# A change to a kernel

A Trainium2 kernel in raw Bass. Each change is traced through the code before it is run; then its result is given, and at the end why.

## The inputs

From the reference program:

~~~python
D_MODEL = 1024
BATCH = 1
SEQ = 256
DEPTH = 2
HEAD_DIM = 64
N_HEADS = D_MODEL // HEAD_DIM
N_MIXERS = 4
GROUP_HEADS = N_HEADS // N_MIXERS
GROUP_WIDTH = GROUP_HEADS * HEAD_DIM
D_FF = 4 * D_MODEL
NORM_EPS = 1e-6
Q_BLOCK = 128
NEG_INF = -1e30
FORCE = 1e30
TINY = 1e-30
N_BUCKETS = 32
MAX_DISTANCE = 128
N_BIAS_HEADS = 3 * GROUP_HEADS
MOBA_BLOCK = 256
MOBA_TOPK = 3
MOBA_Q_CHUNK = 64
NSA_KV_DIM = HEAD_DIM
CMP_LEN = 32
CMP_STRIDE = 16
CMP_HIDDEN = 256
SLC_LEN = 64
SLC_TOPN = 4
WINDOW = 512
DIFF_HALF = HEAD_DIM // 2
SPLIT_SIZES = ((GROUP_WIDTH,) * 3
               + (GROUP_WIDTH,) * 3
               + (GROUP_WIDTH,)
               + (NSA_KV_DIM,) * 6
               + (3 * GROUP_HEADS,)
               + (GROUP_WIDTH,) * 3)
D_IN = sum(SPLIT_SIZES)
GRID_W = 64
CTX_LEN = 256
N_MIXERS_2 = 3
CHUNK = 64
EPS = 1e-6
ALPHA = (2 * DEPTH) ** 0.25
BETA = (8 * DEPTH) ** -0.25
M_INNER = 2 * D_MODEL
M_HEADS = 4
M_DV = M_INNER // M_HEADS
M_DQK = M_DV // 2
def setup_inputs(seed=0):
    out = dict(first_inputs(seed))
    for name, value in second_inputs(seed + 1).items():
        if name != "x":
            out[name + "_2"] = value
    return out
def setup_inputs(seed=0):
    import zlib
    import numpy as np
    out = dict(_drawn_inputs(seed))
    spreads = {}
    factors = {'cmp_pos_k': 8.0,
     'cmp_pos_v': 3.117,
     'diff_lambda': 3.555,
     'ada_b_2': 5.054,
     'ffn_conv_b_2': 8.0,
     'm_conv_b_2': 8.0,
     'm_w_gates_2': 3.162,
     'm_norm_g_2': 8.0,
     'a_w_dq_2': 8.0,
     'a_q_norm_2': 8.0,
     'a_w_uq_2': 8.0,
     'a_w_dkv_2': 3.552,
     'a_kv_norm_2': 8.0,
     'a_w_out_2': 3.721}
    for name, (base, spread) in spreads.items():
        noise = np.random.default_rng([zlib.crc32(name.encode()), seed]).standard_normal(out[name].shape)
        drawn = base * np.exp(spread * noise) if base else spread * noise
        out[name] = jnp.asarray(drawn.astype(out[name].dtype))
    for name, factor in factors.items():
        out[name] = (out[name] * factor).astype(out[name].dtype)
    return out
~~~

## The kernel

This version passes the check below. Parts that the changes do not touch are left out, as marked.

~~~python
import math
from contextlib import ExitStack
import numpy as np
import concourse.bass as bass
from concourse import mybir
P = 128
F32 = mybir.dt.float32
ALU = mybir.AluOpType
ACT = mybir.ActivationFunctionType
AX = mybir.AxisListType.X
D = 1024
KD = D // P
T = 256
T2 = 2 * T
LAT = T
DEPTH = 2
EPS = 1e-6
NEG = -1e30
HD = 64
CMP_N = 15
SLOT = 2048
R = 2
BANKS = 8
SIDE = 4
CMP_W = 4
ADA_W = 24
SIDE_W = CMP_W + ADA_W
ALPHA = (2 * DEPTH) ** 0.25
NFF = 22
MIXER = 61 * 512 + 256
MH = 4
MK = 16
AH = 8
A_SCALE = 192 ** -0.5
OFF = (0, 512, 1024, 1280)
T_AT = (0, 0, T, T)
class Plan:
    def __init__(self):
        self.at, self.n = {}, 0
    def add(self, name, count=1):
        self.at[name] = self.n
        self.n += count
    def __call__(self, name, i=0):
        return self.at[name] + i
# ... lines 45 to 61 left out
UNITS = units()
NU = len(UNITS)
FR = mybir.dt.float32r
# ... lines 65 to 97 left out
def consts_layout():
    p = Plan()
    p.add("ident", 128)
    p.add("ones", 128)
    p.add("rope", 256)
    p.add("tri", 256)
    p.add("pick", 127)
    return p
PAR = params_layout()
PAR1 = params1_layout()
CON = consts_layout()
class Group:
    def __init__(self, name, tickets, K, T_, src, natural=False, fresh=None):
        self.fresh = fresh
        self.name, self.tickets, self.K, self.T, self.src, self.natural = name, tickets, K, T_, src, natural
        across = tickets // (T_ // P) * 4 if natural else tickets
        self.kc = next(c for c in (8, 4, 2) if c * across <= SLOT // P)
        self.slots = -(-K // self.kc)
class Stream:
    def __init__(self):
        self.w, self.g, self.split, self.q = {}, {}, [], 0
        self.n, self.chunks, self.raised = 0, [], 0
        self.cell, self.held = 0, [None] * 4
    def direct(self, name, count=1):
        self.w[name] = self.n
        self.n += count
    def group(self, *a, **kw):
        g = Group(*a, **kw)
        self.g[g.name] = g
        g.w0, g.s0, g.q0 = self.n, len(self.split), self.q
        self.w[g.name] = self.n
        self.n += g.slots
        self.q += g.K
        for j in range(g.slots):
            self.split.append((g.w0 + j, g.q0 + min(g.K, (j + 1) * g.kc) - 1))
        for k in range(g.K):
            self.raised += k < g.K - 1
# ... lines 135 to 138 left out
            for c in mine:
                self.held[c] = g.q0 + k
            self.chunks.append((g, k, self.raised, self.cell, before))
            self.cell = (self.cell + cells) % 4
# ... lines 143 to 175 left out
def ticket_plan():
# ... lines 177 to 179 left out
    for l in range(DEPTH):
# ... lines 181 to 187 left out
        n.add(("vc", l))
        for i in range(NU + 3):
            if i < NU:
                n.add(("S", l, i))
            if i <= ADA_W:
                n.add(("ada", l, i))
            if 0 <= i - 2 < NU:
                n.add(("PT", l, i - 2))
            if 0 <= i - 3 < NU and UNITS[i - 3]["first"]:
                n.add(("O", l, i - 3))
            elif 0 <= i - 3 < NU:
                n.at[("O", l, i - 3)] = n.at[("O", l, i - 4)]
        n.add(("dfn", l))
# ... lines 201 to 254 left out
ST = stream_plan()
N = ticket_plan()
def W(name, i=0):
    return ST.w[name] + i
def G(*name):
    return ST.g[name if len(name) > 1 else name[0]]
class Count:
    def __init__(self):
        self.n = {}
    def __call__(self, sem, more=1):
        self.n[id(sem)] = self.n.get(id(sem), 0) + more
        return self.n[id(sem)]
def build(nc, tokens, stream, side, params, params1, consts, onehot, out, scratch):
    with ExitStack() as ctx:
        def sb(name, shape):
            return ctx.enter_context(nc.sbuf_tensor(name, shape, F32))
        def sem(name):
            return ctx.enter_context(nc.semaphore(name))
        bank = [ctx.enter_context(nc.psum_tensor(f"bank{i}", [P, 512], F32)) for i in range(BANKS)]
        ring = sb("ring", [P, R, SLOT])
        ws = ctx.enter_context(nc.sbuf_tensor("ws", [P, 2, 2, SLOT], FR))
        xs = ctx.enter_context(nc.sbuf_tensor("xs", [P, 2, 4 * T], FR))
# ... lines 277 to 284 left out
        bank_free = [sem(f"bank_free{i}") for i in range(BANKS)]
# ... lines 286 to 294 left out
        def region(off, shape):
            n = int(np.prod(shape))
            ap = arena[:, off:off + n]
            if len(shape) == 2:
                ap = ap.rearrange("p (a b) -> p a b", a=shape[0])
            if len(shape) == 3:
                ap = ap.rearrange("p (a b c) -> p a b c", a=shape[0], b=shape[1])
            return ap
        def par_at(name, i=0, n=1):
            return par[:, PAR(name, i):PAR(name, i) + n]
        def con_at(name, n):
            return con[:, CON(name):CON(name) + n]
# ... lines 307 to 309 left out
        for name, n in (("qk", 16 * T), ("x2", 2 * T), ("x3", 512), ("vn", 6 * T), ("vsw", 280), ("mixed", KD * T),
                        ("act", 32 * T), ("bias", 12 * 384), ("cbias", 128), ("hid", 64), ("hrow", 4 * 128), ("hidg", 64), ("lamp", 64), ("kc", 32), ("vc", 64),
                        ("s", 3 * 384), ("t", 4 * 384), ("pt", 2 * 384), ("st", 8 * NU), ("lam", 64),
                        ("relu", 2 * 512), ("par1", PAR1.n)):
            o.add(name, n)
# ... lines 315 to 332 left out
        ptb = region(o("pt"), (2, 384))
        st = region(o("st"), (NU, 8))
        lam = region(o("lam"), (64,))
        xnat = region(o("act") + 4096, (4, D))
# ... lines 337 to 342 left out
        def par1_at(name, i=0, n=1):
            return par1[:, PAR1(name, i):PAR1(name, i) + n]
# ... lines 345 to 431 left out
        def ps(n, lo=0, hi=512):
            return bank[n % BANKS][:, lo:hi]
        def side_at(j):
            return (j + 1) % SIDE
        SRC = {"mixed": mixed, "act": act, "xm": xm, "xc": xc, "hs": hs, "ckv": ckv, "cq": cq, "aoT": aoT}
        def source(g, k):
            if g.src in ("h", "ffa"):
                return (hT if g.src == "h" else ffa)[:, k, T2 - g.T:]
            return SRC[g.src][:, k, :]
        def split_x(q, i):
            return xs[:, i, ST.chunks[q][3] * T:ST.chunks[q][3] * T + ST.chunks[q][0].T]
        def chunk_end(q):
            g, k, raised = ST.chunks[q][:3]
            if k < g.K - 1:
                return chunk_done, raised
            n = N(g.name) + g.tickets - 1
            return bank_full[n % BANKS], n // BANKS + 1
        def follows(s_):
            return s_ + 1 < len(ST.split) and ST.split[s_ + 1][0] == ST.split[s_][0] + 1
# ... lines 451 to 468 left out
            def load(w):
                sp.wait_ge(slot_done, w - R + 1)
                sp.dma_start(ring[:, w % R, :], stream[w]).then_inc(slot_full[w % R], 16)
            def load_span(first, end):
                with sp.Fori(0, (end - first) // R) as turn:
                    for i in range(R):
                        sp.wait_ge(slot_done, turn * R + (first + i - R + 1))
                        sp.dma_start(ring[:, (first + i) % R, :], stream[turn * R + (first + i)]
                                     ).then_inc(slot_full[(first + i) % R], 16)
                for w in range(end - (end - first) % R, end):
                    load(w)
            def load_side(l, j):
                n = N(("rms1", l)) if j < SIDE else N(("hid", l), j - SIDE) if j < SIDE + CMP_W else N(("ada", l, j - SIDE - CMP_W))
                sp.wait_ge(bank_full[n % BANKS], n // BANKS + 1)
                sp.dma_start(side_slots[:, side_at(j), :], side[SIDE_W * l + j]).then_inc(side_full[side_at(j)], 16)
# ... lines 484 to 501 left out
        def _(pe):
            seen = Count()
            mm = nc.tensor.matmul
            def slot(w, kc):
                n = SLOT // kc
                return ring[:, w % R, 0:kc * n].rearrange("p (k n) -> p k n", k=kc)
            def side_weights(l, j, kc):
                pe.wait_ge(side_full[side_at(j)], 16 * (SIDE_W // SIDE * l + j // SIDE + 1))
                return side_slots[:, side_at(j), :].rearrange("p (k n) -> p k n", k=kc)
            def linear(g, first=0, end=None):
                N0 = N(g.name)
                for k in range(first, g.K if end is None else end):
                    w, j, q = g.w0 + k // g.kc, k % g.kc, g.q0 + k
                    if j == 0:
                        pe.wait_ge(slot_done, w + 1)
# ... lines 517 to 538 left out
            def sum_squares(n, src, chunks, cols, stationary, by_chunk=False):
                if not by_chunk:
                    pe.wait_ge(sq_ready, seen(sq_ready))
                if n >= BANKS:
                    pe.wait_ge(bank_free[n % BANKS], n // BANKS)
                for k in range(chunks):
                    if by_chunk:
                        pe.wait_ge(sq_ready, seen(sq_ready))
                    ins = mm(ps(n, 0, cols), stationary, src(k), start=(k == 0), stop=(k == chunks - 1))
                ins.then_inc(bank_full[n % BANKS], 1)
# ... lines 549 to 564 left out
            for l in range(DEPTH):
# ... lines 566 to 601 left out
                for n in range(N(("vc", l)) - BANKS + 1, N(("vc", l)) + 1):
                    pe.wait_ge(bank_free[n % BANKS], n // BANKS + 1)
                for i in range(NU + 3):
                    if i < NU:
                        u, n = UNITS[i], N(("S", l, i))
                        lo, hi = u["r"], u["r"] + u["kk"]
# ... lines 608 to 617 left out
                    if i <= ADA_W:
# ... lines 619 to 634 left out
                        ins.then_inc(bank_full[n % BANKS], 1)
                    if 0 <= i - 2 < NU:
                        j = i - 2
                        u, n = UNITS[j], N(("PT", l, j))
# ... lines 639 to 649 left out
                        ins.then_inc(bank_full[n % BANKS], 1)
                    if 0 <= i - 3 < NU:
                        j = i - 3
                        u, n = UNITS[j], N(("O", l, j))
# ... lines 654 to 756 left out
            def layer_norm(i, lo, name):
                n = N(("mean", i))
                if n >= BANKS:
                    pe.wait_ge(bank_free[n % BANKS], n // BANKS)
                for k in range(KD):
                    pe.wait_ge(bank_free[N(name, k) % BANKS], N(name, k) // BANKS + 1)
                    ins = mm(ps(n, 0, T2 - lo), ones, xT[:, k, lo:], start=(k == 0), stop=(k == KD - 1))
                ins.then_inc(bank_full[n % BANKS], 1)
                sum_squares(N(("var", i)), lambda k: sq2[:, k, lo:], KD, T2 - lo, ones, True)
            def ffn(l):
                for i in range((NFF // 2, 6)[l]):
                    linear(G("ffn_in", l, i))
                linear(G("ffn_out", l))
# ... lines 770 to 828 left out
        def _(act_):
# ... lines 830 to 835 left out
            def weights_to(s_):
                while fed["w"] <= s_:
                    i = fed["w"]
                    w = ST.split[i][0]
                    act_.wait_ge(slot_full[w % R], 16 * (w // R + 1))
                    if i >= 2:
                        act_.wait_ge(*chunk_end(ST.split[i - 2][1]))
                    for half in range(2):
                        c = slice(half * SLOT // 2, (half + 1) * SLOT // 2)
                        do(ws[:, i % 2, 0, c], ring[:, w % R, c], ACT.Copy).then_inc(w_high, 1)
                    fed["w"] += 1
            def feed_to(q_):
                while fed["q"] <= q_:
                    q = fed["q"]
                    g, k, _, _, before = ST.chunks[q]
                    s_ = g.s0 + k // g.kc
                    weights_to(s_)
                    if g.src == "ffa":
                        act_.wait_ge(ffa_ready, NFF * g.name[1] + k + 1)
                    elif g.fresh is not None:
                        act_.wait_ge(h_ready, KD * g.fresh + k + 1)
                    if before is not None:
                        act_.wait_ge(*chunk_end(before))
                    do(split_x(q, 0), source(g, k), ACT.Copy).then_inc(x_high, 1)
                    fed["q"] += 1
                    if (k % g.kc == 1 or k == g.K - 1) and follows(s_):
                        weights_to(s_ + 1)
            def feed(g, more=0):
                feed_to(g.q0 + g.K - 1 + more)
            def squares(dst, src):
                do(dst, src, ACT.Square).then_inc(sq_ready, 1)
            def norm_squares(name):
                for k in range(KD):
                    if name:
                        act_.wait_ge(bank_free[N(name, k) % BANKS], N(name, k) // BANKS + 1)
                    squares(act[:, k, :], xT[:, k, LAT:])
            def rstd(n, cols, count):
                act_.wait_ge(bank_full[n % BANKS], n // BANKS + 1)
                do(stat[:, 1, 0:cols], ps(n, 0, cols), ACT.Ln, bias=eps[:, :], scale=1.0 / count).then_inc(bank_free[n % BANKS], 1)
                act_.wait_ge(bank_free[n % BANKS], n // BANKS + 1)
                do(stat[:, 0, 0:cols], stat[:, 1, 0:cols], ACT.Exp, scale=-0.5).then_inc(rstd_ready, 1)
            act_.wait_ge(bank_full[N("bias") % BANKS], N("bias") // BANKS + 1)
            do(relu[0:12, 0, :], bank[N("bias") % BANKS][0:12, :], ACT.Copy).then_inc(bank_free[N("bias") % BANKS], 1)
            for k in range(KD):
                act_.wait_ge(bank_full[N("xT", k) % BANKS], N("xT", k) // BANKS + 1)
                do(xT[:, k, :], ps(N("xT", k)), ACT.Copy).then_inc(bank_free[N("xT", k) % BANKS], 1)
            act_.wait_ge(bank_free[N("xT", KD - 1) % BANKS], N("xT", KD - 1) // BANKS + 1)
            do(cs[:, :], par_at("cond", 0, 16), ACT.Silu).then_inc(cs_ready, 1)
            for l in range(DEPTH):
                norm_squares(("down", l - 1) if l else None)
                rstd(N(("rms1", l)), T, D)
                act_.wait_ge(lam_sum, seen(lam_sum))
                do(lam[:, 2:4], lam[:, 0:2], ACT.Exp).then_inc(lam_exp, 1)
                for i in range(3):
                    g = G("proj", l, i)
                    feed(g, 1)
                    for p in range(g.tickets):
                        n = N(g.name) + p
                        act_.wait_ge(bank_full[n % BANKS], n // BANKS + 1)
                        piece = 8 * i + p
                        if piece < 16:
                            do(qk[:, piece, :], ps(n, 0, T), ACT.Copy).then_inc(bank_free[n % BANKS], 1)
                        else:
                            do(x2[0:64, piece - 16, :], bank[n % BANKS][0:64, 0:T], ACT.Copy)
                            do(x2[64:128, piece - 16, 0:T - 1], bank[n % BANKS][64:128, 1:T], ACT.Copy).then_inc(bank_free[n % BANKS], 1)
                feed(G("nat", l))
                for t in range(2):
                    n = N(("nat", l), 2 * t)
                    act_.wait_ge(bank_full[n % BANKS], n // BANKS + 1)
                    do(vn[:, 0:2, t, :], ps(n).rearrange("p (a b) -> p a b", a=2), ACT.Copy).then_inc(bank_free[n % BANKS], 1)
                    n += 1
                    act_.wait_ge(bank_full[n % BANKS], n // BANKS + 1)
                    do(vn[:, 2, t, :], ps(n, 0, T), ACT.Copy)
                    do(vsw[:, t, :], ps(n, T, T + 140), ACT.Copy).then_inc(bank_free[n % BANKS], 1)
                act_.wait_ge(bank_free[N(("nat", l), 1) % BANKS], N(("nat", l), 1) // BANKS + 1)
                act_.wait_ge(bank_free[N(("nat", l), 3) % BANKS], N(("nat", l), 3) // BANKS + 1)
                do(lam[:, 16:40].rearrange("p (a b) -> p a b", a=2), vsw[:, :, 128:140], ACT.Exp, scale=-1.0
                   ).then_inc(gate_exp, 1)
                for i in range(4):
                    act_.wait_ge(bank_free[N(("hidT", l)) % BANKS], N(("hidT", l)) // BANKS + 1)
                    do(hidg[:, i, :], hid[:, i, :], ACT.Gelu_apprx_tanh, bias=hid[:, i, 15:16]).then_inc(hid_ready, 1)
                n = N(("kc", l))
                act_.wait_ge(bank_full[n % BANKS], n // BANKS + 1)
                do(kcT, ps(n, 0, 16), ACT.Copy).then_inc(bank_free[n % BANKS], 1)
                n = N(("vc", l))
                act_.wait_ge(bank_full[n % BANKS], n // BANKS + 1)
                do(vc[0:16, :], bank[n % BANKS][0:16, 0:64], ACT.Copy).then_inc(bank_free[n % BANKS], 1)
                for i in range(NU + 3):
                    if i < NU:
                        u, s, t = UNITS[i], sbuf[:, i % 3, :], tbuf[:, i % 2, :]
                        act_.wait_ge(logits_ready, seen(logits_ready))
                        if u["kind"] == "sb":
                            do(t, s, ACT.Abs).then_inc(act_own, 1)
                            act_.wait_ge(act_own, own(act_own))
                            do(t, t, ACT.Exp, scale=-1.0).then_inc(act_own, 1)
                            act_.wait_ge(act_own, own(act_own))
                            do(t, t, ACT.Ln, bias=one[:, :]).then_inc(exp_ready, 1)
                        elif u["kind"] == "cmp":
                            do(s[:, 0:16], s[:, 0:16], ACT.Exp, bias=st[:, i, 0:1])
                            do(s[:, 16:32], s[:, 16:32], ACT.Exp, bias=st[:, i, 1:2]).then_inc(exp_ready, 1)
                        else:
                            do(s[:, 0:128], s[:, 0:128], ACT.Exp, bias=st[:, i, 0:1], accum_out=st[:, i, 2:3])
                            do(s[:, 128:384], s[:, 128:384], ACT.Exp, bias=st[:, i, 1:2],
                               accum_out=st[:, i, 3:4]).then_inc(exp_ready, 1)
                    if i < ADA_W:
                        n = N(("ada", l, i))
                        act_.wait_ge(bank_full[n % BANKS], n // BANKS + 1)
                        do(arow[:, i % 2, :], bank[n % BANKS][0:2, 0:T], ACT.Copy).then_inc(mod_rows, 1)
                    if 0 <= i - 1 < NU and UNITS[i - 1]["kind"] == "sb":
                        s = sbuf[:, (i - 1) % 3, :]
                        act_.wait_ge(arg_ready, seen(arg_ready))
                        do(s, s, ACT.Exp).then_inc(sb_ready, 1)
                    if 0 <= i - 2 < NU:
                        j = i - 2
                        n = N(("PT", l, j))
                        act_.wait_ge(bank_full[n % BANKS], n // BANKS + 1)
                        if UNITS[j]["kind"] == "cmp":
                            do(ptb[0:16, j % 2, 0:256], bank[n % BANKS][0:16, 0:256], ACT.Copy).then_inc(bank_free[n % BANKS], 1)
                        else:
                            do(ptb[:, j % 2, :], ps(n, 0, 384), ACT.Copy).then_inc(bank_free[n % BANKS], 1)
                    if 0 <= i - 3 < NU and UNITS[i - 3]["last"]:
                        u, n = UNITS[i - 3], N(("O", l, i - 3))
                        act_.wait_ge(bank_full[n % BANKS], n // BANKS + 1)
                        half = slice(u["row"], u["row"] + 64)
                        do(mixed[half, u["chunk"], :], bank[n % BANKS][half, 0:T], ACT.Copy).then_inc(bank_free[n % BANKS], 1)
                act_.wait_ge(bank_free[N(("O", l, NU - 1)) % BANKS], N(("O", l, NU - 1)) // BANKS + 1)
                squares(relu[:, 0, :].rearrange("p (a b) -> p a b", a=2), mixed[:, 6:8, :])
                rstd(N(("dfn", l)), 512, HD)
                act_.wait_ge(dfn_ready, l + 1)
                feed(G("out", l))
                norm_squares(("out", l))
                rstd(N(("rms2", l)), T, D)
                for i in range(4):
                    g = G("up", l, i)
                    feed(g, int(i < 3))
                    for p in range(8):
                        n = N(g.name) + p
                        act_.wait_ge(bank_full[n % BANKS], n // BANKS + 1)
                        if 8 * i + p >= 4:
                            act_.wait_ge(act_ready, seen(act_ready))
                        do(relu[:, (p % 4) // 2, (p % 2) * T:(p % 2 + 1) * T], ps(n, 0, T), ACT.Relu).then_inc(bank_free[n % BANKS], 1)
                act_.wait_ge(act_ready, seen(act_ready, 4))
                feed(G("down", l))
            norm_squares(("down", DEPTH - 1))
            rstd(N("rmsf"), T, D)
            def scale_residual(fresh, lo, half):
                act_.wait_ge(h_ready, KD * (fresh + 1))
                x = xT[:, half * KD // 2:(half + 1) * KD // 2, lo:]
                do(x, x, ACT.Copy, scale=ALPHA).then_inc(scaled_ready, 1)
            def centre_tap(dst, n, cols, w, b):
                return do(dst, ps(n, 0, cols), ACT.Identity, scale=w[:, 1:2], bias=b)
            for i in range(5):
                if i < 4:
                    nxt = G("m_up", i)
                for k in range(KD):
                    if i < 4:
                        feed_to(nxt.q0 + k)
                    if i and 1 <= k < 3:
                        for p in range(2 * k - 2, 2 * k):
                            j = 4 * (i - 1) + p
                            n = N(("m_up", i - 1), p)
                            act_.wait_ge(bank_full[n % BANKS], n // BANKS + 1)
                            if j >= 4:
                                act_.wait_ge(silu_ready, j - 3)
                            centre_tap(mqk[:, j % 4, :], n, T2, par_at("mconv_w", 3 * j, 3), par_at("mconv_b", j))
                            do(xm[:, j, :], ps(n), ACT.Copy).then_inc(bank_free[n % BANKS], 1)
                    if i and 2 <= k < 6:
                        j = 4 * (i - 1) + k - 2
                        act_.wait_ge(conv_ready, seen(conv_ready))
                        do(xc[:, j, :], mqk[:, j % 4, :], ACT.Silu).then_inc(silu_ready, 1)
                    if i == 1 and k >= 6:
                        scale_residual(4, 0, k - 6)
            act_.wait_ge(bank_free[N("m_gates") % BANKS], N("m_gates") // BANKS + 1)
            do(grow[64:128, 1, :], grow[64:128, 0, :], ACT.Abs).then_inc(act_own, 1)
            act_.wait_ge(act_own, own(act_own))
            do(grow[64:128, 1, :], grow[64:128, 1, :], ACT.Exp, scale=-1.0).then_inc(act_own, 1)
            act_.wait_ge(act_own, own(act_own))
            do(grow[64:128, 1, :], grow[64:128, 1, :], ACT.Ln, bias=one[64:128, :]).then_inc(lng_ready, 1)
            feed_to(G("m_v", 0).q0 + 9)
            act_.wait_ge(rows_ready, seen(rows_ready))
            do(rows[0:64, 1, :], rows[0:64, 1, :], ACT.Exp, scale=-1.0).then_inc(floor_ready, 1)
            for h in range(MH):
                feed(G("m_v", h), 2)
                for t in range(4):
                    n = N(("m_v", h), t)
                    act_.wait_ge(bank_full[n % BANKS], n // BANKS + 1)
                    do(mv[:, t, h * T2:(h + 1) * T2], ps(n), ACT.Copy).then_inc(bank_free[n % BANKS], 1)
                if h == 0:
                    n = N("m_aT")
                    act_.wait_ge(bank_full[n % BANKS], n // BANKS + 1)
                    do(aT.rearrange("p a b -> p (a b)"), ps(n, 0, 256), ACT.Copy).then_inc(bank_free[n % BANKS], 1)
            for h in range(MH):
                g = G("m_qk", h)
                feed_to(g.q0 + 5)
                if h:
                    rstd(N(("m_rms", h - 1)), T2, T2)
                for z, spans in enumerate((((0, 512), (640, 1280), (1408, 1536)), ((0, 128), (256, 1152), (1280, 1536)))):
                    feed_to(g.q0 + 5 + 5 * z)
                    act_.wait_ge(D_ready, seen(D_ready))
                    for lo, hi in spans:
                        ins = do(mP[:, z, lo:hi], mP[:, z, lo:hi], ACT.Exp, scale=-1.0)
                    ins.then_inc(E_ready, 1)
                feed(g)
                for j in range(4):
                    n = N(("m_qk", h), j)
                    act_.wait_ge(bank_full[n % BANKS], n // BANKS + 1)
                    (do(mqk[:, j, :], ps(n), ACT.Copy, scale=1.0 if j < 2 else 1.0 / 16)).then_inc(bank_free[n % BANKS], 1)
                feed(G("m_og", h), int(h < 3))
                for j in range(4):
                    n = N(("m_og", h), j)
                    act_.wait_ge(bank_full[n % BANKS], n // BANKS + 1)
                    do(og[:, j, :], ps(n), ACT.Sigmoid).then_inc(bank_free[n % BANKS], 1)
                act_.wait_ge(bank_free[N(("m_PV", h), 3) % BANKS], N(("m_PV", h), 3) // BANKS + 1)
                do(mqk.rearrange("p a b -> p (a b)"), hs[:, 4 * h:4 * h + 4, :].rearrange("p a b -> p (a b)"), ACT.Square
                   ).then_inc(sq_ready, 1)
            rstd(N(("m_rms", MH - 1)), T2, T2)
            act_.wait_ge(hs_ready, 2 * MH)
            feed(G("m_out"))
            def layer_norm(i, lo):
                for k in range(KD):
                    act_.wait_ge(centred_ready, KD * i + k + 1)
                    squares(sq2[:, k, lo:], xT[:, k, lo:])
                rstd(N(("var", i)), T2 - lo, D)
            def ffn(l, lo):
                groups, per = ((NFF // 2, 2), (6, 4))[l]
                for i in range(groups + 1):
                    last = i == groups
                    nxt = G("ffn_out", l) if last else G("ffn_in", l, i)
                    before = G("ffn_in", l, i - 1).tickets // 2 if i else 0
                    start = int(l == 0 and not last)
                    for k in range(KD):
                        feed_to(nxt.q0 + k)
                        for p in range(before):
                            if k != start + 2 * p // before:
# ... lines 1070 to 1159 left out
        def _(dve):
# ... lines 1161 to 1165 left out
            def weights_to(s_):
                while fed["w"] <= s_:
                    i = fed["w"]
                    w = ST.split[i][0]
                    for half in range(2):
                        c = slice(half * SLOT // 2, (half + 1) * SLOT // 2)
                        dve.wait_ge(w_high, 2 * i + half + 1)
                        ins = v.tensor_tensor(ws[:, i % 2, 1, c], ring[:, w % R, c], ws[:, i % 2, 0, c].bitcast(F32), ALU.subtract)
                    ins.then_inc(slot_done, 1)
                    fed["w"] += 1
            def feed_to(q_):
                while fed["q"] <= q_:
                    q = fed["q"]
                    g, k, _, _, before = ST.chunks[q]
                    s_ = g.s0 + k // g.kc
                    weights_to(s_)
                    if g.src == "ffa":
                        dve.wait_ge(ffa_ready, NFF * g.name[1] + k + 1)
                    elif g.fresh is not None:
                        dve.wait_ge(h_ready, KD * g.fresh + k + 1)
                    dve.wait_ge(x_high, q + 1)
                    v.tensor_tensor(split_x(q, 1), source(g, k), split_x(q, 0).bitcast(F32),
                                    ALU.subtract).then_inc(x_done, 1)
                    fed["q"] += 1
                    if (k % g.kc == 1 or k == g.K - 1) and follows(s_):
                        weights_to(s_ + 1)
            def feed(g, more=0):
                feed_to(g.q0 + g.K - 1 + more)
            def normed(gain, g):
                dve.wait_ge(rstd_ready, seen(rstd_ready))
                for k in range(KD + 1):
                    if k < KD:
                        stt(hT[:, k, LAT:], xT[:, k, LAT:], par_at(gain, k), stat[:, 0, 0:T], ALU.mult, ALU.mult
                            ).then_inc(h_ready, 1)
                    if k:
                        feed_to(g.q0 + k - 1)
            v.memset(eps[:, :], EPS).then_inc(small_ready, 1)
            v.memset(one[:, :], 1.0).then_inc(small_ready, 1)
# ... lines 1204 to 1207 left out
            for l in range(DEPTH):
# ... lines 1209 to 1220 left out
                v.tensor_scalar(lam[:, 6:7], par_at(("subln", l)), 1.0 - lam_init, None, ALU.mult).then_inc(dve_own, 1)
                dve.wait_ge(dve_own, own(dve_own))
                for i in range(3):
                    feed(G("proj", l, i), 1)
                dve.wait_ge(bank_free[N(("proj", l, 2)) % BANKS], N(("proj", l, 2)) // BANKS + 1)
                dve.wait_ge(bank_free[N(("proj", l, 2), 1) % BANKS], N(("proj", l, 2), 1) // BANKS + 1)
                for b in range(2):
                    xv = x2[:, b, :].rearrange("p (c j e) -> p e j c", j=8, e=2)
                    v.tensor_copy(x3[:, b, 0:8, 0:CMP_N], xv[:, 0, :, 0:15])
                    v.tensor_copy(x3[:, b, 8:16, 0:CMP_N], xv[:, 0, :, 1:16])
                    ins = v.tensor_copy(x3[:, b, :, 15], par1_at(("pos", l), 16 * b, 16))
                ins.then_inc(x3_ready, 1)
                feed(G("nat", l))
                for i in range(4):
                    n = N(("hid", l), i)
                    dve.wait_ge(bank_full[n % BANKS], n // BANKS + 1)
                    v.tensor_copy(hrow[:, i, :], bank[n % BANKS][0:16, 0:P]).then_inc(bank_free[n % BANKS], 1)
                n = N(("hidT", l))
                dve.wait_ge(bank_full[n % BANKS], n // BANKS + 1)
                v.tensor_copy(hid.rearrange("p a b -> p (a b)"), ps(n, 0, 64)).then_inc(bank_free[n % BANKS], 1)
                dve.wait_ge(gate_exp, seen(gate_exp))
                v.tensor_scalar(lam[:, 16:40], lam[:, 16:40], 1.0, None, ALU.add).then_inc(dve_own, 1)
                dve.wait_ge(dve_own, own(dve_own))
                v.reciprocal(lam[:, 16:40], lam[:, 16:40]).then_inc(dve_own, 1)
                dve.wait_ge(dve_own, own(dve_own))
                gates = lam[:, 16:40].rearrange("p (a b) -> p a b", a=2)
                if l == 0:
                    dve.wait_ge(dma_bias, 32)
                    v.tensor_copy(bias[:, :, 0:128], hankel[:, :, 0:128][:, :, ::-1])
                    v.tensor_copy(bias[:, :, 128:384], hankel[:, :, ::-1])
                    for q in range(2):
                        ins = v.tensor_copy(cbias[:, :, 16 * q:16 * q + CMP_N], tz[:, :, P * q:P * q + 225:16][:, :, ::-1])
                    ins.then_inc(dve_own, 1)
                    dve.wait_ge(dve_own, own(dve_own))
                for i in range(NU + 1):
                    if i < NU:
                        u, s, n = UNITS[i], sbuf[:, i % 3, :], N(("S", l, i))
                    if 1 <= i <= ADA_W + 1:
                        n = N(("ada", l, i - 1))
                        dve.wait_ge(bank_full[n % BANKS], n // BANKS + 1)
                        if i <= ADA_W:
                            dve.wait_ge(mod_rows, seen(mod_rows))
                        if i == 1:
                            v.tensor_copy(scrap[:, 0:1], eps[:, :]).then_inc(bank_free[n % BANKS], 1)
                        else:
                            c = 4 * (i - 2)
                            v.tensor_tensor(mod[:, l, c:c + 4], ps(n, T, T + 4), par1_at(("ada_b", l), c, 4), ALU.add).then_inc(bank_free[n % BANKS], 1)
                    if i < NU:
                        n = N(("S", l, i))
                        scale = u["kk"] ** -0.5
                        dve.wait_ge(bank_full[n % BANKS], n // BANKS + 1)
                        if u["kind"] == "sb":
                            stt(s, ps(n, 0, 384), scale, par1_at("strict", 0, 384), ALU.mult, ALU.add).then_inc(bank_free[n % BANKS], 1)
                            dve.wait_ge(bank_free[n % BANKS], n // BANKS + 1)
                            v.tensor_scalar(tbuf[:, 2 + i % 2, :], s, 0.0, None, ALU.max).then_inc(logits_ready, 1)
                        elif u["kind"] == "cmp":
                            stt(s[:, 0:32], ps(n, 0, 32), scale, cbias[:, u["h"], :], ALU.mult, ALU.add).then_inc(bank_free[n % BANKS], 1)
                            dve.wait_ge(bank_free[n % BANKS], n // BANKS + 1)
                            v.tensor_reduce(st[:, i, 0:2], s[:, 0:32].rearrange("p (a b) -> p a b", a=2), AX, ALU.max,
                                            negate=True).then_inc(logits_ready, 1)
                        else:
                            stt(s, ps(n, 0, 384), scale, bias[:, u["bias"], :], ALU.mult, ALU.add).then_inc(bank_free[n % BANKS], 1)
                            dve.wait_ge(bank_free[n % BANKS], n // BANKS + 1)
                            v.tensor_reduce(st[:, i, 0:1], s[:, 0:128], AX, ALU.max, negate=True)
                            v.tensor_reduce(st[:, i, 1:2], s[:, 128:384], AX, ALU.max, negate=True
                                            ).then_inc(logits_ready, 1)
                    if i >= 1:
                        j = i - 1
                        u, s = UNITS[j], sbuf[:, j % 3, :]
                        dve.wait_ge(exp_ready, seen(exp_ready))
                        if u["kind"] == "sb":
                            t, m = tbuf[:, j % 2, :], tbuf[:, 2 + j % 2, :]
                            for lo, hi in ((0, 128), (128, 384)):
                                ins = v.tensor_tensor_scan(t[:, lo:hi][:, ::-1], m[:, lo:hi][:, ::-1],
                                                           t[:, lo:hi][:, ::-1], 0.0, ALU.add, ALU.add)
                            ins.then_inc(dve_own, 1)
                            dve.wait_ge(dve_own, own(dve_own))
                            v.tensor_tensor(s, s, t, ALU.subtract).then_inc(arg_ready, 1)
                            continue
                        w = 128
                        if u["kind"] == "cmp":
                            w = 16
                            v.tensor_tensor(s[:, 0:32], s[:, 0:32], par1_at("cmask", 0, 32), ALU.mult).then_inc(dve_own, 1)
                            dve.wait_ge(dve_own, own(dve_own))
                            v.tensor_reduce(st[:, j, 2:4], s[:, 0:32].rearrange("p (a b) -> p a b", a=2), AX,
                                                     ALU.add).then_inc(dve_own, 1)
                            dve.wait_ge(dve_own, own(dve_own))
                            v.tensor_scalar(st[:, j, 2:4], st[:, j, 2:4], 1e-30, None, ALU.max).then_inc(dve_own, 1)
                            dve.wait_ge(dve_own, own(dve_own))
                        v.reciprocal(st[:, j, 4:6], st[:, j, 2:4]).then_inc(dve_own, 1)
                        dve.wait_ge(dve_own, own(dve_own))
                        if "gate" in u:
                            v.tensor_tensor(st[:, j, 4:6], st[:, j, 4:6], gates[:, :, u["gate"]], ALU.mult).then_inc(dve_own, 1)
                            dve.wait_ge(dve_own, own(dve_own))
                        if u.get("c"):
                            v.tensor_scalar(st[:, j, 4:6], st[:, j, 4:6], lam[:, 5:6], None, ALU.mult).then_inc(dve_own, 1)
                            dve.wait_ge(dve_own, own(dve_own))
                        end = 32 if u["kind"] == "cmp" else 384
                        v.tensor_scalar(s[:, 0:w], s[:, 0:w], st[:, j, 4:5], None, ALU.mult)
                        v.tensor_scalar(s[:, w:end], s[:, w:end], st[:, j, 5:6], None, ALU.mult).then_inc(p_ready, 1)
                dve.wait_ge(bank_free[N(("ada", l, ADA_W)) % BANKS], N(("ada", l, ADA_W)) // BANKS + 1)
                for c in (16, 64):
                    ins = v.tensor_scalar(mod[:, l, c:c + 16], mod[:, l, c:c + 16], 1.0, None, ALU.add)
                ins.then_inc(dve_own, 1)
                dve.wait_ge(dve_own, own(dve_own))
                dve.wait_ge(rstd_ready, seen(rstd_ready))
                m = mixed[:, 6:8, :]
                stt(m, m, lam[:, 6:7], stat[:, 0, :].rearrange("p (a b) -> p a b", a=2), ALU.mult, ALU.mult).then_inc(dfn_ready, 1)
                dve.wait_ge(dfn_ready, own(dfn_ready))
                for n in range(N(("O", l, NU - 1)) - BANKS + 1, N(("O", l, NU - 1)) + 1):
                    dve.wait_ge(bank_free[n % BANKS], n // BANKS + 1)
                feed(G("out", l))
                def residual(name):
                    for g in range(KD):
                        n = N((name, l), g)
                        dve.wait_ge(bank_full[n % BANKS], n // BANKS + 1)
                        v.tensor_tensor(xT[:, g, LAT:], xT[:, g, LAT:], ps(n, 0, T), ALU.add).then_inc(bank_free[n % BANKS], 1)
                residual("out")
                normed(("g_mlp", l), G("up", l, 0))
                for i in range(4):
                    g = G("up", l, i)
                    feed(g, int(i < 3))
                    for p in range(8):
                        dve.wait_ge(bank_free[(N(g.name) + p) % BANKS], (N(g.name) + p) // BANKS + 1)
                        r = relu[:, (p % 4) // 2, (p % 2) * T:(p % 2 + 1) * T]
                        ins = v.tensor_tensor(act[:, 8 * i + p, :], r, r, ALU.mult)
                        if i == 3 and p == 7:
                            ins.then_inc(act_ready, 1)
                            dve.wait_ge(act_ready, own(act_ready))
                        else:
                            own(act_ready)
                            ins.then_inc(act_ready, 1)
                feed(G("down", l))
                residual("down")
            def mod_at(l, part, k, seg):
                c = 2 * (KD * part + k) + 1 - seg
                return mod[:, l, c:c + 1]
            def modulate(l, part, k, segs=(0, 1)):
                for seg in segs:
                    t = slice(seg * T, seg * T + T)
                    ins = v.tensor_scalar(hT[:, k, t], xT[:, k, t], mod_at(l, part + 1, k, seg), mod_at(l, part, k, seg),
                                          ALU.mult, ALU.add)
                ins.then_inc(h_ready, 1)
            def outer_taps(dst, src, w, segs):
                d3, s3 = (a.rearrange("p (a b) -> p a b", a=segs) for a in (dst, src))
                stt(d3[:, :, 1:T], s3[:, :, 0:T - 1], w[:, 0:1], d3[:, :, 1:T], ALU.mult, ALU.add).then_inc(dve_own, 1)
                dve.wait_ge(dve_own, own(dve_own))
                stt(d3[:, :, 0:T - 1], s3[:, :, 1:T], w[:, 2:3], d3[:, :, 0:T - 1], ALU.mult, ALU.add).then_inc(conv_ready, 1)
            dve.wait_ge(rstd_ready, seen(rstd_ready))
            for k in range(KD):
                stt(xT[:, k, LAT:], xT[:, k, LAT:], par_at("g_final", k), stat[:, 0, 0:T], ALU.mult, ALU.mult
                    ).then_inc(dve_own, 1)
                if k:
                    feed_to(G("m_up", 0).q0 + k - 1)
                dve.wait_ge(dve_own, own(dve_own))
                modulate(0, 0, k)
            for i in range(5):
                if i < 4:
                    nxt = G("m_up", i)
                for k in range(KD):
                    if i < 4:
                        feed_to(nxt.q0 + k)
                    if i and 1 <= k < 5:
                        j = 4 * (i - 1) + k - 1
                        n = N(("m_up", i - 1), k - 1)
                        dve.wait_ge(bank_free[n % BANKS], n // BANKS + 1)
                        outer_taps(mqk[:, j % 4, :], xm[:, j, :], par_at("mconv_w", 3 * j, 3), 2)
            n = N("m_gates")
            dve.wait_ge(bank_full[n % BANKS], n // BANKS + 1)
            v.tensor_scalar(grow[0:64, 0, :], bank[n % BANKS][0:64, :], par_at("b_gates")[0:64, :], None, ALU.add
                            ).then_inc(slot_done, 1)
            v.tensor_scalar(grow[64:128, 0, :], bank[n % BANKS][64:128, :], par_at("b_gates")[64:128, :], None,
                                    ALU.add).then_inc(bank_free[n % BANKS], 1)
            dve.wait_ge(bank_free[n % BANKS], n // BANKS + 1)
            v.tensor_scalar(grow[64:128, 2, :], grow[64:128, 0, :], 0.0, None, ALU.min).then_inc(dve_own, 1)
            dve.wait_ge(dve_own, own(dve_own))
            feed_to(G("m_v", 0).q0)
            dve.wait_ge(lng_ready, seen(lng_ready))
            q = G("m_v", 0).q0
            def both_ways(dst, a, b, base, op0, op1, q):
                f = slice(base, base + 32)
                g = slice(base + 32, base + 64)
                v.tensor_tensor_scan(dst[f, :], a[f, :], b[f, :], 0.0, op0, op1)
                v.tensor_tensor_scan(dst[g, 0:T][:, ::-1], a[g, 0:T][:, ::-1], b[g, 0:T][:, ::-1], 0.0, op0, op1).then_inc(dve_own, 1)
                feed_to(q + 1)
                dve.wait_ge(dve_own, own(dve_own))
                v.tensor_tensor_scan(dst[g, T:T2][:, ::-1], a[g, T:T2][:, ::-1], b[g, T:T2][:, ::-1], dst[g, 0:1],
                                              op0, op1).then_inc(dve_own, 1)
                feed_to(q + 2)
                dve.wait_ge(dve_own, own(dve_own))
            both_ways(grow[:, 3, :], grow[:, 2, :], grow[:, 1, :], 64, ALU.add, ALU.subtract, q)
            v.tensor_copy(grow[0:64, 4, :], grow[64:128, 3, :]).then_inc(dve_own, 1)
            feed_to(q + 3)
            dve.wait_ge(dve_own, own(dve_own))
            v.tensor_tensor(grow[0:64, 5, :], grow[0:64, 0, :], grow[0:64, 4, :], ALU.subtract).then_inc(dve_own, 1)
            feed_to(q + 4)
            dve.wait_ge(dve_own, own(dve_own))
            both_ways(rows[:, 0, :], grow[:, 5, :], grow[:, 5, :], 0, ALU.max, ALU.max, q + 4)
            v.tensor_tensor(rows[0:64, 1, :], grow[0:64, 4, :], rows[0:64, 0, :], ALU.add).then_inc(rows_ready, 1)
            for h in range(MH):
                feed(G("m_v", h), 2)
            dve.wait_ge(floor_ready, seen(floor_ready))
            dve.wait_ge(bank_free[N("m_aT") % BANKS], N("m_aT") // BANKS + 1)
            v.memset(mP[:, 1, 128:256], 0.0)
            v.memset(mP[:, 1, 1152:1280], 0.0).then_inc(dve_own, 1)
            dve.wait_ge(dve_own, own(dve_own))
            spans = (((0, 512), (128, 512), (256, 512), (384, 512)), ((0, 512), (0, 512), (256, 384), (256, 512)))
            def normed_head(h, half):
                if half == 0:
                    dve.wait_ge(rstd_ready, seen(rstd_ready))
                for k in range(4 * h + 2 * half, 4 * h + 2 * half + 2):
                    ins = stt(hs[:, k, :], hs[:, k, :], par_at("m_norm", k), stat[:, 0, :], ALU.mult, ALU.mult)
                ins.then_inc(hs_ready, 1)
                dve.wait_ge(hs_ready, own(hs_ready))
            for h in range(MH):
                g = G("m_qk", h)
                feed_to(g.q0 + 1)
                v.memset(mP[:, 0, 512:640], 0.0)
                v.memset(mP[:, 0, 1280:1408], 0.0).then_inc(dve_own, 1)
                dve.wait_ge(dve_own, own(dve_own))
                for z in range(2):
                    feed_to(g.q0 + 3 + 5 * z)
                    n = N(("m_max", h), z)
                    dve.wait_ge(bank_full[n % BANKS], n // BANKS + 1)
# ... lines 1445 to 1451 left out
                    dve.wait_ge(bank_free[n % BANKS], n // BANKS + 1)
                    feed_to(g.q0 + 4 + 5 * z)
                    for s_ in range(4):
                        d = OFF[s_] + s_ * P - T_AT[s_]
                        ins = v.tensor_tensor(mP[:, z, d:d + P], mP[:, z, d:d + P], con_at("tri", 256)[:, z * P:(z + 1) * P],
                                              ALU.max)
                    ins.then_inc(D_ready, 1)
                    feed_to(g.q0 + 5 + 5 * z)
                    if h and z == 0:
                        for half in range(2):
                            feed_to(g.q0 + 6 + half)
                            normed_head(h - 1, half)
                feed(g, 2)
# ... lines 1465 to 1475 left out
                gates = G("m_og", h)
                feed_to(gates.q0 + 4)
                n = N(("m_den", h))
                dve.wait_ge(bank_full[n % BANKS], n // BANKS + 1)
# ... lines 1480 to 1484 left out
                v.reciprocal(rows[0:64, 2, :], rows[0:64, 2, :]).then_inc(rden_ready, 1)
                feed_to(gates.q0 + 5)
                for z in range(2):
                    n = N(("m_rec", h), z)
# ... lines 1489 to 1493 left out
                    if z == 0:
                        feed_to(gates.q0 + 6)
                dve.wait_ge(bank_free[n % BANKS], n // BANKS + 1)
                v.tensor_tensor(mP[:, 0, :], mP[:, 0, :], mP[:, 1, :], ALU.add).then_inc(W_ready, 1)
# ... lines 1498 to 1505 left out
            def residual2(name, l, part, segs):
                feed(G(*name) if isinstance(name, tuple) else G(name))
                dve.wait_ge(scaled_ready, seen(scaled_ready, 2))
                for g in range(KD):
                    n = N(name, g)
                    dve.wait_ge(bank_full[n % BANKS], n // BANKS + 1)
                    for seg in segs:
                        t = slice(seg * T, seg * T + T)
                        ins = stt(xT[:, g, t], ps(n, (seg - segs[0]) * T, (seg - segs[0] + 1) * T), mod_at(l, part, g, seg),
                                  xT[:, g, t], ALU.mult, ALU.add)
                    ins.then_inc(bank_free[n % BANKS], 1)
                dve.wait_ge(bank_free[n % BANKS], n // BANKS + 1)
            def layer_norm(i, l, s_, lo, mod_by=None, g=None):
# ... lines 1519 to 1525 left out
                for k in range(KD):
                    stt(xT[:, k, lo:], xT[:, k, lo:], par_at(("ln_g", l, s_), k), stat[:, 0, 0:T2 - lo], ALU.mult, ALU.mult
                        ).then_inc(dve_own, 1)
                    if k and g:
                        feed_to(g.q0 + k - 1)
                    dve.wait_ge(dve_own, own(dve_own))
                    v.tensor_scalar(xT[:, k, lo:], xT[:, k, lo:], par_at(("ln_b", l, s_), k), None, ALU.add
# ... lines 1533 to 1536 left out
            def ffn(l, segs):
                lo = segs[0] * T
                groups, per = ((NFF // 2, 2), (6, 4))[l]
                for i in range(groups + 1):
# ... lines 1541 to 1543 left out
                    for k in range(KD):
                        feed_to(nxt.q0 + k)
                        if 1 <= k < 1 + before:
                            j = per * (i - 1) + k - 1
# ... lines 1548 to 1567 left out
            def rotate(dst, n, lo):
                v.tensor_tensor(rt[0:64, 0, :], bank[n % BANKS][0:64, lo:lo + T], rope[0:64, :], ALU.mult)
                v.tensor_tensor(rt[0:64, 1, :], bank[n % BANKS][64:128, lo:lo + T], rope[64:128, :], ALU.mult).then_inc(dve_own, 1)
                dve.wait_ge(dve_own, own(dve_own))
                return v.tensor_tensor(dst, rt[0:64, 0, :], rt[0:64, 1, :], ALU.add)
# ... lines 1573 to 1616 left out
    def put(name, a):
        c[:, CON(name):CON(name) + a.shape[1]] = a
# ... lines 1619 to 1641 left out
def cols(v):
    return np.asarray(v).reshape(-1, P).T
def pack_params1(x, strict, cmask):
    a = np.zeros((P, PAR1.n), np.float32)
    def put(name, v):
        v = np.asarray(v)
        a[:v.shape[0], PAR1(name):PAR1(name) + v.shape[1]] = v
# ... lines 1649 to 1662 left out
def pack_params(x):
    a = np.zeros((P, PAR.n), np.float32)
    def put(name, v):
        v = np.asarray(v)
        a[:v.shape[0], PAR(name):PAR(name) + v.shape[1]] = v
    for l in range(DEPTH):
        put(("g_attn", l), cols(x["norm_attn"][l]))
        put(("g_mlp", l), cols(x["norm_mlp"][l]))
        put(("subln", l), np.tile(x["diff_subln"][l], 2)[:, None])
# ... lines 1672 to 1694 left out
    def put(w, a, kc=None, s=s):
        k = a.shape[0] // P
        full = np.zeros((kc or k, P, SLOT // (kc or k)), np.float32)
        full[:k, :, :a.shape[1]] = a.reshape(k, P, a.shape[1])
        s[w] = full.transpose(1, 0, 2).reshape(P, SLOT)
    def group(name, *parts):
        g = ST.g[name]
        m = np.concatenate(parts, 1)
        for j in range(g.slots):
            rows = m[j * g.kc * P:(j + 1) * g.kc * P]
            put(g.w0 + j, rows, g.kc)
    for l in range(DEPTH):
        w = np.asarray(x["w_in"][l])
        def c(lo, n):
            return w[:, lo:lo + n]
# ... lines 1710 to 1758 left out
def kernel(**inputs):
# ... lines 1760 to 1773 left out
    args = [nc.dram_tensor(name, a.shape, F32, kind="ExternalInput").ap() for name, a in arrays.items()]
    args.append(nc.dram_tensor("out_0", (1, T, D), F32, kind="ExternalOutput").ap())
    args.append(nc.dram_tensor("bias_vectors", (12, 512), F32, kind="Internal").ap())
# ... lines 1777 to 1780 left out
~~~

## The check

Each version is built for the chip and then run in the instruction-level simulator with its race detector on. The run must end, and the outputs must be finite and agree with the reference within bounds. A version can fail by a data race, a semaphore race, a deadlock, NaN or inf, wrong values, a read of memory that it has not written, or a refusal by the build. The simulator fills memory that was never written with NaN and refuses most reads of bytes that still belong to an earlier tile.

## Change 1, to the kernel above

~~~diff
--- before.py
+++ after.py
@@ -960,6 +960,7 @@
                         do(mixed[half, u["chunk"], :], bank[n % BANKS][half, 0:T], ACT.Copy).then_inc(bank_free[n % BANKS], 1)
                 act_.wait_ge(bank_free[N(("O", l, NU - 1)) % BANKS], N(("O", l, NU - 1)) // BANKS + 1)
                 squares(relu[:, 0, :].rearrange("p (a b) -> p a b", a=2), mixed[:, 6:8, :])
+                feed_to(G("out", l).q0 + 3)
                 rstd(N(("dfn", l)), 512, HD)
                 act_.wait_ge(dfn_ready, l + 1)
                 feed(G("out", l))
@@ -1323,12 +1324,13 @@
                     ins = v.tensor_scalar(mod[:, l, c:c + 16], mod[:, l, c:c + 16], 1.0, None, ALU.add)
                 ins.then_inc(dve_own, 1)
                 dve.wait_ge(dve_own, own(dve_own))
+                for n in range(N(("O", l, NU - 1)) - BANKS + 1, N(("O", l, NU - 1)) + 1):
+                    dve.wait_ge(bank_free[n % BANKS], n // BANKS + 1)
+                feed_to(G("out", l).q0 + 3)
                 dve.wait_ge(rstd_ready, seen(rstd_ready))
                 m = mixed[:, 6:8, :]
                 stt(m, m, lam[:, 6:7], stat[:, 0, :].rearrange("p (a b) -> p a b", a=2), ALU.mult, ALU.mult).then_inc(dfn_ready, 1)
                 dve.wait_ge(dfn_ready, own(dfn_ready))
-                for n in range(N(("O", l, NU - 1)) - BANKS + 1, N(("O", l, NU - 1)) + 1):
-                    dve.wait_ge(bank_free[n % BANKS], n // BANKS + 1)
                 feed(G("out", l))
                 def residual(name):
                     for g in range(KD):
~~~

### Trace

1. Diff, in order.
 - ACT, per layer l: `feed_to(G("out", l).q0 + 3)` is added between the dfn squares and `rstd(N(("dfn", l)), 512, HD)`. It touches `ring`, `ws`, `xs`, `mixed[:, 0:4]`, `slot_full`, `w_high`, `x_high` and the chunk-end semaphores.
 - DVE: the loop over the eight `bank_free` waits ending at `("O", l, NU-1)` moves up, and `feed_to(G("out", l).q0 + 3)` follows it, both before the `rstd_ready` wait. It touches `ring`, `ws`, `xs`, `mixed[:, 0:4]`, `w_high`, `x_high`, `slot_done`, `x_done`.
 - DVE: the same wait loop is removed from its old place before `feed(G("out", l))`.

2. Data of the early chunks. `source(g, k)` for k = 0..3 reads `mixed[:, 0..3, :]`, while the dfn scaling rewrites only `mixed[:, 6:8, :]`. ACT writes `mixed` from the O banks, each copy raising `bank_free`. ACT waits for the last O ticket before the squares, and its queue is strict FIFO. DVE now passes the moved eight-bank wait before its early reads. The early reads are therefore covered, and chunks 6 and 7 are still split after `dfn_ready`. This closes.

3. Shape of the group. `residual("out")` reads eight tickets g = 0..7, one bank each (`ps(n, 0, T)`). With 8 tickets, `c * 8 <= 16` gives kc = 2. The matrix has 1024 rows, so K = 8 and slots = 4. Split entries s0..s0+3 cover chunks (0,1), (2,3), (4,5), (6,7), with consecutive ring indices.

4. ACT's added call by hand.
 - q0: `weights_to(s0)` needs `chunk_end` of entry s0-2, an earlier group. The x cell's `before` also belongs to an earlier chunk: a T-wide chunk has one 256-column cell of four, so q0..q0+3 fill the four cells. The lines assigning `before` are partly left out.
 - q0+1: k % 2 == 1 and `follows(s0)` holds, so `weights_to(s0+1)` needs entry s0-1, again an earlier group.
 - q0+2: x split only.
 - q0+3: x split, then k % 2 == 1 again and `follows(s0+1)` holds, so `weights_to(s0+2)` runs inside this call. With i = s0+2 it executes `act_.wait_ge(*chunk_end(ST.split[i - 2][1]))`. `split[s0][1]` is q0+1, and k = 1 < K-1, so the wait is on `chunk_done` reaching `raised` for chunk 1 of this very group.
 The call thus asks for more than four splits: it asks that PE finish chunk 1 of "out".

5. Can PE finish chunk 1 while ACT stands there? A chunk contributes to all eight tickets, and the first chunk starts each of the eight banks. Eight consecutive tickets cover all eight banks, including the one holding the dfn sum of squares. If dfn is the ticket right before "out", out ticket 7 is dfn + 8, the same bank. That bank is released only by `rstd`: `do(stat[:, 1, 0:cols], ps(n, 0, cols), ACT.Ln, ...).then_inc(bank_free[n % BANKS], 1)`. That instruction is on ACT after the added call. The PE wait inside `linear` is left out, but every printed PE writer has the form `bank_free[n % BANKS], n // BANKS`; for ticket dfn + 8 this needs the dfn release.

6. Is there an escape through an earlier prefetch or smaller matmuls? A previous group's last chunk can have prefetched at most its following entry, s0, so s0+2 is still pending. `chunk_done` is what ACT uses to overwrite `ws` half i % 2 = s0 % 2, so it must mean that all eight products of chunk 1 have read it. Chunk 1 therefore cannot be done with ticket 7 unstarted. Without the PE wait, the matmul would overwrite the dfn bank unordered with Ln; the printed convention indicates that the wait exists.

7. The cycle. ACT waits for `chunk_done` from PE. PE waits for `bank_free` of the dfn bank. That increment comes from ACT's Ln, queued behind ACT's wait. `sq_ready` was raised before the call, so PE does produce the dfn sum, but nobody reads it.

8. Does DVE break it? Its own `feed_to(q0+3)` also reaches `weights_to(s0+2)`, which waits for `w_high` at 2 * i + 1. ACT issues that increment after its blocked wait, so DVE stops as well, before `rstd_ready`. The ring refill is not at fault: DVE raises `slot_done` for s0 and s0+1, letting SP load s0+2's slot.

9. The moved bank waits. They need only earlier O, PT, S and ada releases, by ACT and by DVE instructions already issued. None depends on the new feed, so the move is harmless.

10. Weighing. Steps 4, 5 and 7 give a cycle ACT → PE → ACT independent of timing, met in layer 0. The look-ahead at k = 3 reaches one weight slot too far before the dfn bank is free. No data fault precedes it on the printed lines. The forecast is a deadlock.

Verdict before the run: it deadlocks (chance of passing: 4 in 100).

### Result

The version deadlocked.

~~~text
DeadlockException: Deadlock detected!
simulate(): machine quiescent with 49 timeline(s) still parked — deadlock:
  core 0 I-15211: parked on SemWait { wait: SyncWait { sync_type: semaphore, id: 110, ant_name: Some("chunk_multiplied"), wait_mode: sem_ge_imm, wait_value: Some(30), wait_reg: None }, receive_overhead_ns: 8 }
  core 0 I-1711: parked on SemWait { wait: SyncWait { sync_type: semaphore, id: 119, ant_name: Some("bank_free0"), wait_mode: sem_ge_imm, wait_value: Some(18), wait_reg: None }, receive_overhead_ns: 29 }
[cut]
~~~

## Trying a fix

Steps 4, 5 and 7 found it. `chunk_multiplied` 30 is 28 earlier raises (seven from each of four groups) plus two for "out" chunk 1; `bank_free0` 18 fits out ticket 144 awaiting dfn ticket 136. The early feed must stop before the third weight slot, on both engines.

~~~diff
--- before.py
+++ after.py
@@ -961,5 +961,5 @@
                 act_.wait_ge(bank_free[N(("O", l, NU - 1)) % BANKS], N(("O", l, NU - 1)) // BANKS + 1)
                 squares(relu[:, 0, :].rearrange("p (a b) -> p a b", a=2), mixed[:, 6:8, :])
-                feed_to(G("out", l).q0 + 3)
+                feed_to(G("out", l).q0 + 2)
                 rstd(N(("dfn", l)), 512, HD)
                 act_.wait_ge(dfn_ready, l + 1)
@@ -1327,5 +1327,5 @@
                 for n in range(N(("O", l, NU - 1)) - BANKS + 1, N(("O", l, NU - 1)) + 1):
                     dve.wait_ge(bank_free[n % BANKS], n // BANKS + 1)
-                feed_to(G("out", l).q0 + 3)
+                feed_to(G("out", l).q0 + 2)
                 dve.wait_ge(rstd_ready, seen(rstd_ready))
                 m = mixed[:, 6:8, :]
~~~

With `q0 + 2`, the look-ahead at k = 1 prepares the second weight slot and k = 2 has no look-ahead. Both weight halves and three x cells then wait only for earlier groups, so ACT reaches `rstd` and frees the dfn bank. Chunks 0 to 2 avoid `mixed[:, 6:8, :]`. The remaining risk is a left-out load order in SP or a left-out PE wait; both slots fit in the ring, so that risk is small. Chance of passing: 91 in 100.

The patched version passed the check.

The run confirms that stopping both early feeds at `q0 + 2` ends the deadlock; the patched version was not run on a chip. It cures the fault and keeps the early split of chunks 0 to 2, giving up that of chunk 3. Leaving out only the look-ahead at k = 3, on both engines, would also stop before the third weight slot and might keep chunk 3 early (not run). The share of "seven from each of four groups" and the ticket numbers rest on left-out plan lines.

## Why change 1 failed

The rule comes from the code: with kc = 2, `feed_to` at k = 3 also prepares the group's third weight slot, and that needs the end of the group's own chunk 1. Before the change, ACT ran the Ln that frees the dfn bank ahead of its `feed(G("out", l))`.

Both patched lines are needed: DVE left at `+ 3` would wait for an `x_high` that ACT raises only after `dfn_ready`.

The Trainium skill describes ScalarE's queue as strict FIFO, so a chip would hang in the same way (not run).

The trace in hindsight. Step 4 decided it, by seeing that the look-ahead at k = 3 waits for chunk 1 of the same group; steps 5 and 7 closed the cycle, and all three hold. Step 5 rested on two unseen things, the PE wait inside `linear` and the placing of "out" tickets directly after dfn; the parked `bank_free0` wait supports both, though the message does not name its engine. Step 9's finding that the moved bank waits are harmless is supported by the patched version, which keeps them and passes.

To carry over. When operand preparation is moved ahead of an instruction that frees a PSUM bank, follow the feeder's look-ahead at the last index asked for, and check that no wait in it needs a matmul which itself needs that bank.
